# A change to a kernel

A Trainium2 kernel in raw Bass. Each change is traced through the code before it is run; then its result is given, and at the end why.

## The inputs

From the reference program:

~~~python
D_MODEL = 1024
BATCH = 1
SEQ = 256
DEPTH = 2
A_HEAD_DIM = 64
A_HEADS = D_MODEL // A_HEAD_DIM
DILATED_PAIRS = ((128, 1), (512, 4), (2048, 16))
DBLK = 128
MLA_HEADS = D_MODEL // 64
Q_RANK = 3 * D_MODEL // 8
KV_RANK = D_MODEL // 4
NOPE_DIM = 64
ROPE_DIM = 32
QK_DIM = NOPE_DIM + ROPE_DIM
V_DIM = 64
QBLK = 128
ROPE_THETA = 10000.0
N_EXPERTS = 64
N_GROUPS = 8
TOPK_GROUPS = 4
TOP_K = 6
EXPERT_DIM = D_MODEL // 4
SHARED_DIM = D_MODEL // 4
ROUTED_SCALE = 2.5
EXPERT_BLOCK = 256
NORM_EPS = 1e-6
kernel_name = 'yoco_dilated_mla_moe_adaln_block'
_drawn_inputs = setup_inputs
def setup_inputs(seed: int = 0) -> dict:
    key = jax.random.key(seed)
    ks = jax.random.split(key, 40)
    ctr = [0]
    def nxt():
        ctr[0] += 1
        return ks[ctr[0] - 1]
    f32 = jnp.float32
    D = D_MODEL
    n_a, n_b = _layer_split()
    def w(shape, fan_in, scale=1.0):
        return jax.random.normal(nxt(), shape, f32) * (scale * fan_in ** -0.5)
    def gain(shape):
        return 1.0 + 0.05 * jax.random.normal(nxt(), shape, f32)
    def small(shape, s):
        return s * jax.random.normal(nxt(), shape, f32)
    x = jax.random.normal(nxt(), (BATCH, SEQ, D), f32)
    c = jax.random.normal(nxt(), (BATCH, D), f32)
    pos = (jnp.arange(SEQ, dtype=jnp.int32)[None, :]
           + jax.random.randint(nxt(), (BATCH, 1), 0, 64, dtype=jnp.int32))
    return {
        'x': x, 'c': c, 'pos': pos,
        'ada_w': w((DEPTH, D, 6 * D), D, 0.5),
        'ada_b': small((DEPTH, 6 * D), 0.05),
        'norm1_g': gain((DEPTH, D)),
        'norm2_g': gain((DEPTH, D)),
        'a_w_qkv': w((n_a, D, 3 * A_HEADS * A_HEAD_DIM), D),
        'a_q_norm': gain((n_a, A_HEAD_DIM)),
        'a_k_norm': gain((n_a, A_HEAD_DIM)),
        'a_w_o': w((n_a, A_HEADS * A_HEAD_DIM, D), A_HEADS * A_HEAD_DIM),
        'kv_ada_w': w((D, 2 * D), D, 0.5),
        'kv_ada_b': small((2 * D,), 0.05),
        'kv_norm_g': gain((D,)),
        'kv_w_down': w((D, KV_RANK + ROPE_DIM), D),
        'kv_latent_norm': gain((KV_RANK,)),
        'kv_w_uk': w((KV_RANK, MLA_HEADS * NOPE_DIM), KV_RANK),
        'kv_w_uv': w((KV_RANK, MLA_HEADS * V_DIM), KV_RANK),
        'kv_k_norm': gain((QK_DIM,)),
        'b_w_dq': w((n_b, D, Q_RANK), D),
        'b_q_latent_norm': gain((n_b, Q_RANK)),
        'b_w_uq': w((n_b, Q_RANK, MLA_HEADS * QK_DIM), Q_RANK),
        'b_q_norm': gain((n_b, QK_DIM)),
        'b_w_o': w((n_b, MLA_HEADS * V_DIM, D), MLA_HEADS * V_DIM),
        'moe_w_router': w((DEPTH, D, N_EXPERTS), D),
        'moe_router_bias': small((DEPTH, N_EXPERTS), 0.01),
        'moe_w_gate_up': w((DEPTH, N_EXPERTS, D, 2 * EXPERT_DIM), D),
        'moe_w_down': w((DEPTH, N_EXPERTS, EXPERT_DIM, D), EXPERT_DIM),
        'moe_shared_gate_up': w((DEPTH, D, 2 * SHARED_DIM), D),
        'moe_shared_down': w((DEPTH, SHARED_DIM, D), SHARED_DIM),
    }
def setup_inputs(seed=0):
    import zlib
    import numpy as np
    out = dict(_drawn_inputs(seed))
    spreads = {}
    factors = {'kv_norm_g': 4.284,
     'kv_latent_norm': 3.358,
     'kv_k_norm': 5.584,
     'b_q_latent_norm': 4.97,
     'b_q_norm': 7.57}
    for name, (base, spread) in spreads.items():
        noise = np.random.default_rng([zlib.crc32(name.encode()), seed]).standard_normal(out[name].shape)
        drawn = base * np.exp(spread * noise) if base else spread * noise
        out[name] = __import__('jax').numpy.asarray(drawn.astype(out[name].dtype))
    for name, factor in factors.items():
        out[name] = (out[name] * factor).astype(out[name].dtype)
    return out
~~~

## The kernel

This version passes the check below. Parts that the changes do not touch are left out, as marked.

~~~python
import itertools
from contextlib import ExitStack
import numpy as np
import concourse.bass as bass
from concourse import mybir
P = 128
F32 = mybir.dt.float32
F32R = mybir.dt.float32r
I32 = mybir.dt.int32
ALU = mybir.AluOpType
ACT = mybir.ActivationFunctionType
AX_X = mybir.AxisListType.X
N = 256
NT = N // P
D = 1024
KT = D // P
H = 16
# ... lines 18 to 42 left out
SC = 3 * P
PASSES, PARTS, RANK_OF = [], [], []
# ... lines 45 to 54 left out
        for s0 in range(0, width, tile):
# ... lines 56 to 76 left out
NP = len(PASSES)
# ... lines 78 to 167 left out
def build(nc: bass.Bass, t: dict, out: bass.AP):
    with ExitStack() as ctx:
        sems = {}
        def sem(name):
            if name not in sems:
                sems[name] = ctx.enter_context(nc.semaphore(name))
            return sems[name]
        def sb(name, shape, dt=F32, scope=ctx):
            return scope.enter_context(nc.sbuf_tensor(name, shape, dt))
        bank = [ctx.enter_context(nc.psum_tensor(f"bank{i}", [P, 512], F32)) for i in range(8)]
# ... lines 178 to 197 left out
        mod = sb("mod", [P, 2 * 48 + 16])
# ... lines 199 to 203 left out
        def const(name, rows=P):
            return cst[0:rows, CO[name][0]:CO[name][1]]
        def col(name, i=0, n=1, rows=P):
            return vcol[0:rows, VR[name][0] + i:VR[name][0] + i + n]
# ... lines 208 to 210 left out
        with ExitStack() as att:
# ... lines 212 to 219 left out
            ada_row = sb("ada_row", [P, 512], scope=att)
# ... lines 221 to 232 left out
                pT_sb = sb("pT_sb", [P, 4, SC], scope=heads)
# ... lines 234 to 303 left out
        def rows_loads():
            loads_a, loads_b = [], []
            for name in ("ada_b", "norm1_g", "norm2_g", "kv_ada_b", "kv_norm_g", "b_q_latent_norm", "kv_latent_norm"):
# ... lines 307 to 329 left out
                chunk(("ada", g, k), src.rearrange("(p k) n -> p k n", k=KT)[:, k:k + 1, j * ADA:(j + 1) * ADA], 1, ADA)
        ADA_IN_WO = (3, 5)
        ADA_TURN = {1: 4, 2: 5, 6: 6, 3: 7, 4: 8, 5: 9}
# ... lines 333 to 340 stand in the diff
            ada_chunks(g, 0, KT)
        for l in range(2):
            if l == 1:
# ... lines 344 to 427 left out
        ada_0 = [ring_pair(0), ring_pair(2), as_block(w_gu_1[1]), as_block(kT)]
        qkv_rows = [qkv_w[j // 2][:, :, :].rearrange("p k n -> p (k n)")[:, (j % 2) * CH:(j % 2 + 1) * CH]
                    .rearrange("p (k n) -> p k n", k=2) for j in range(4)]
        row_of = {g: late_row if g in ADA_IN_WO else ada_row for g in ADA_TURN}
# ... lines 432 to 444 left out
        def _(sp):
# ... lines 446 to 460 left out
            def gate_bias(l, g):
                c0 = (2 + 3 * g) * D
                sp.dma_start(gate[:, g, :], t["ada_b"][l:l + 1, c0:c0 + D].broadcast_to([P, D])).then_inc(sem("gate_in"), 16)
# ... lines 464 to 500 left out
            for l in range(2):
                if l == 0:
                    sp.dma_start(x[:, :, :], t["x"].rearrange("b (t p) d -> p (b t) d", p=P)).then_inc(sem("x_in"), 16)
                    for j in range(4):
                        by_p = t["ada_w"][0].rearrange("(p k) n -> p k n", k=KT)
                        for s in range(2):
                            sp.dma_start(ada_0[j][:, :, s, :], by_p[:, :, s * D + j * N:s * D + (j + 1) * N])\
                              .then_inc(sem(f"ada_0_in{j}"), 16)
# ... lines 509 to 521 left out
                    sp.wait_ge(sem("ada_0_used"), 1)
                    load_chunks(order[1:3])
                    sp.wait_ge(sem("ada_0_used"), 2)
# ... lines 525 to 556 left out
                else:
# ... lines 558 to 560 left out
                    sp.wait_ge(sem("row_sb"), PART_ROW + 1)
# ... lines 562 to 606 left out
                if l == 0:
# ... lines 608 to 610 left out
                    sp.wait_ge(sem("gu_done0"), 2 * (NP - 2))
# ... lines 612 to 616 left out
                sp.wait_ge(sem(f"gu_done{l}"), 2 * NP)
                sp.wait_ge(sem(f"down_done{l}"), 2 * NP)
                trips = sp.value_load(tab_i[0:1, ITEMS:ITEMS + 1], min_val=NP, max_val=NP + OVER // 2)
                with sp.If(trips > NP):
                    with sp.Fori(NP, trips) as p:
                        sp.wait_ge(sem(f"gu_done{l}"), 2 * p)
                        sp.wait_ge(sem(f"down_done{l}"), 2 * p)
                        for u in range(2):
                            e = sp.value_load(tab_i[0:1, bass.ds(2 * p + (E + u - 2 * NP), 1)], min_val=0, max_val=E - 1)
# ... lines 626 to 646 left out
        def _(pe):
# ... lines 648 to 653 left out
            def mm(o, a, b, first, last):
                return nc.tensor.matmul(o, a, b, start=first, stop=last)
            def tr(o, a, rows=P):
                return nc.tensor.transpose(o, a, const("ident")[0:rows, 0:rows])
            def fill(n, w=None, b=5):
                w = cst if w is None else w
                for _ in range(n):
                    mm(bank[b][:, 0:N], w[:, 0:P], w[:, 0:N], True, True)
            def ada_4_steps():
                for k in range(ADA_4_PE):
                    wait_between(pe, ADA_4_UNIT[k])
                    for q in range(4):
                        last = mm(bank[7][32 * q:32 * q + 1, :], csilu[:, k:k + 1], ada_4[k][:, q * 512:(q + 1) * 512], k == 0,
                                  k == ADA_4_PE - 1)
                last.then_inc(sem("ada_sums"), 1)
            def norm_transposes(n):
# ... lines 670 to 673 left out
                for j in range(4):
                    if j % 2 == 0:
                        pe.wait_ge(sem("xn_ready"), 2 * n + 1 + j // 2)
                    for kk in range(2):
                        for ti in range(NT):
# ... lines 679 to 688 stand in the diff
                pe.wait_ge(sem("gate_sb"), GATES_BY[g])
                if g == 4:
                    pe.wait_ge(sem("ada_4_used"), KT - ADA_4_PE)
# ... lines 692 to 696 left out
                for q in range(4):
                    last = mm(bank[7][32 * q:32 * q + 1, :], const("ones")[:, 0:1], sums[:, q * 512:(q + 1) * 512], True, True)
                last.then_inc(sem("ada_sums"), 1)
            def ada_steps(g, k0, k1):
                for k in range(k0, k1):
                    w = use(("ada", g, k))
                    for q in range(4):
                        last = mm(bank[7][32 * q:32 * q + 1, :], csilu[:, k:k + 1], w[:, 0, q * 512:(q + 1) * 512], k == 0,
                                  k == KT - 1)
                    used(("ada", g, k), last)
            def gate_half(n, half, b=7):
                g = GATE_GROUP[n]
                q = 2 * (n % 2) + half
                if n != 1:
                    pe.wait_ge(sem("mod_sb"), ADA_TURN[g] + 1)
                if n != 1 and b == 7:
                    pe.wait_ge(sem("gate_sb"), 2 * n + half)
                mm(bank[b][:, :], const("quarters")[:, q:q + 1].broadcast_to([P, P]), row_of[g][:, :], True, True)\
                    .then_inc(sem("gate_ps"), 1)
            def moe_modulation():
                freed(pe, ("ada", 5, KT - 1))
                for m in range(KT):
                    last = mm(bank[5][:, m:m + 1], acc[:, m * P:(m + 1) * P], const("ones")[:, 0:1], True, True)
                last.then_inc(sem("ada_ps"), 1)
                pe.wait_ge(sem("x_part"), 9)
                for half, b in enumerate((7, 6)):
                    mm(bank[b][:, :], const("ones"), acc[:, D + half * 512:D + (half + 1) * 512], True, True)\
                        .then_inc(sem("gate_ps"), 1)
            def attention(l, q_of, k_of):
                heads, pairs = H * l, H // 2 * l
                def scores(g):
                    if g >= 2:
                        pe.wait_ge(sem("s_ready"), heads + 2 * g - 2)
                    elif l == 1 and g == 1:
                        pe.wait_ge(sem("mT_act"), 8)
                        pe.wait_ge(sem("mT_dve"), 8)
                    for c0, c1, kn in ((0, P, P), (P, SC, N)):
                        for h in (2 * g, 2 * g + 1):
                            last = mm(bank[h % 4][:, c0:c1], q_of(h)[:, c0:c0 + P], k_of(h)[:, 0:kn], True, True)
# ... lines 736 to 739 left out
                        pe.wait_ge(sem("pT_sb"), heads + h - 1)
                    for c in range(3):
                        last = tr(bank[4 + h % 2][:, c * P:(c + 1) * P], p_sb[:, h % 4, c * P:(c + 1) * P])
                    last.then_inc(sem("pT_ps"), 1)
                def values(g):
                    pe.wait_ge(sem("pT_sb"), heads + 2 * g + 2)
                    if g >= 1:
                        pe.wait_ge(sem("o_sb"), pairs + g)
                    for q, c, ti in ((0, 0, 0), (1, 1, 0), (1, 2, 1)):
                        for u, h in enumerate((2 * g, 2 * g + 1)):
                            last = mm(bank[6][u * HD:(u + 1) * HD, q * P:(q + 1) * P], v_sb[:, ti, h * HD:(h + 1) * HD],
# ... lines 751 to 761 left out
                for g in range(H // 2 + 3):
                    if g < H // 2:
                        scores(g)
                        if l == 0 and g == 1:
                            ada_columns(2, 4)
# ... lines 767 to 771 left out
                        if l == 1 and g == 1:
                            pe.wait_ge(sem("diag"), 1)
                            for half in range(2):
                                mm(bank[6 + half][:, :], const("ones"), diag[:, 4 * half:4 * half + 4, :]
                                   .rearrange("p k n -> p (k n)"), True, True).then_inc(sem("gate_ps"), 1)
# ... lines 777 to 784 stand in the diff
                    if 2 <= g < H // 2 + 2:
                        p_transposes(2 * g - 4)
                        if l == 0 and g == 2:
                            ada_steps(6, 1, 3)
                            pe.wait_ge(sem("gate_sb"), 4)
                        p_transposes(2 * g - 3)
# ... lines 791 to 797 stand in the diff
                for c in range(1, 4):
                    if c < 3:
                        w = use(("wo", l, c))
                    else:
                        pe.wait_ge(sem("wo_in"), 16 * (l + 1))
                        w = wo_last
                    for ti in range(NT):
                        for k in range(KT):
                            last = mm(bank[WO_BANK[c]][:, ti * N:(ti + 1) * N], hT[:, k, ti * P:(ti + 1) * P], w[:, k, :],
                                      k == 0, k == KT - 1)
                    if c < 3:
# ... lines 809 to 811 left out
                if l == 0:
                    ada_sums(3)
                    fill(2)
                    ada_columns(3)
                else:
                    moe_modulation()
            def experts(l):
# ... lines 819 to 833 left out
                def shared_gate_up(j, f, b):
                    w = use(("sgu", l, j))
                    for k in range(KT):
                        last = mm(bank[b][:, f * N:(f + 1) * N], w[:, k, f * P:(f + 1) * P], hT[:, k, :], k == 0, k == KT - 1)
# ... lines 838 to 843 left out
                mm(bank[4][:, 0:E], const("tri"), chosen[:, 0, :], True, True)
                mm(bank[4][:, E:2 * E], const("ones"), chosen[:, 0, :], True, False)
                mm(bank[4][:, E:2 * E], const("tri"), chosen[:, 1, :], False, True).then_inc(sem("ranks"), 1)
                for ti in range(NT):
                    mm(bank[5][0:E, 0:E], const("ones")[:, 0:E], chosen[:, ti, :], ti == 0, ti == NT - 1)
                for ti in range(NT):
                    last = mm(bank[5][0:E, E:E + 1], chosen[:, ti, :], const("ones")[:, 0:1], ti == 0, ti == NT - 1)
                last.then_inc(sem("ranks"), 1)
                shared_gate_up(0, 1, 6)
                def gather_half(i, half, banks=(4, 7)):
                    pe.wait_ge(sem(f"sel_ready{l}"), i + 1)
                    for kk in range(4):
                        o = bank[banks[kk // 2]][:, (kk % 2) * N:(kk % 2 + 1) * N]
                        for ti in range(NT):
                            for h in (h_hi, h_lo):
                                last = mm(o, h[:, ti, 4 * half + kk, :], sel[:, ti, :], ti == 0 and h is h_hi,
                                          ti == NT - 1 and h is h_lo)
                    last.then_inc(sem(f"gath_done{l}"), 1)
                def gather_pair(p):
                    pe.wait_ge(sem(f"sel_ready{l}"), p - (NP - NP // 2 - 1))
# ... lines 864 to 869 left out
                def gate_up(p, halves=(0, 1)):
                    if p >= 3:
                        pe.wait_ge(sem(f"st_ready{l}"), p)
                    for half in halves:
                        pe.wait_ge(sem(f"xg_ready{l}"), 1 + half if p == 0 else 2 * (p // 2) + 2)
                        for j in positions(p):
                            wait_unit(pe, l, ("gu", j, half))
                        for kk in range(KT // 2):
                            k = half * KT // 2 + kk
                            for c0, w, j, _ in PASSES[p]:
                                c = P * (p % 2) + c0
                                last = mm(bank[GU_BANK[p]][c0:c0 + w, :], xg[l][p // 2 % 2][:, k, c:c + w],
                                          gu_half(l, j, half)[:, kk, :], k == 0, k == KT - 1)
                        last.then_inc(sem(f"gu_done{l}"), 1)
# ... lines 884 to 939 left out
                def residual():
                    for ti in range(NT):
                        for half in range(2):
                            nc.tensor.matmul(bank[2 * ti + half][:, :], const("ident"), x[:, ti, half * 512:(half + 1) * 512],
# ... lines 944 to 949 left out
                mm(bank[1][0:1, 0:E], const("row")[0:E, :], hot[:, :], True, True).then_inc(sem("tables_ps"), 1)
                gate_up(0)
# ... lines 952 to 959 left out
                mm(bank[1][0:E, 128:131], const("tri")[0:E, 0:E], flag[:, 0:3], True, False)
                mm(bank[1][0:E, 129:131], const("ones")[0:E, 0:E], flag[:, 0:2], False, False)
                mm(bank[1][0:E, 130:131], const("ones")[0:E, 0:E], flag[:, 0:1], False, True)
                mm(bank[1][0:1, 132:133], flag[:, 3:4], const("ones")[0:E, 0:1], True, True).then_inc(sem("tables_ps"), 1)
                gate_up(1, (0,))
                pe.wait_ge(sem("tables_sb"), 3 * l + TABT_SB)
                for r in range(2):
                    for ti in range(NT):
                        last = mm(bank[0][:, (2 * r + ti) * E:(2 * r + ti + 1) * E], rtT[:, r, ti * P:(ti + 1) * P], hot[:, :],
                                  True, True)
                last.then_inc(sem("tables_ps"), 1)
                gate_up(1, (1,))
# ... lines 972 to 979 left out
                def over_slots(ti):
                    o = bank[5][:, 256 + ti * OVER:256 + (ti + 1) * OVER]
                    mm(o, rtT[:, 0, ti * P:(ti + 1) * P], onehot[:, 4, :], True, False)
                    mm(o, const("ones")[0:E, :], onehot[:, 3, :], False, True)
# ... lines 984 to 991 left out
                over_slots(1)
                for ti in range(NT):
# ... lines 994 to 999 stand in the diff
                for p in range(2, NP):
                    if p == SHARED_UP:
# ... lines 1002 to 1008 stand in the diff
                    scatter(p)
                    if p == NP - 1:
                        gate_up(p, (1,))
                    middle(p)
                    if p < NP - 2:
# ... lines 1014 to 1022 left out
                trips = pe.value_load(tab_i[0:1, ITEMS:ITEMS + 1], min_val=NP, max_val=NP + OVER // 2)
                with pe.If(trips > NP):
                    with pe.Fori(NP, trips) as p:
# ... lines 1026 to 1029 left out
                        pe.wait_ge(sem(f"over_in{l}"), 64 * p - 64 * (NP - 1))
                        for k in range(KT):
                            for u in range(2):
                                last = mm(bank[5][u * C:(u + 1) * C, :], xg[l][0][:, k, u * C:(u + 1) * C],
# ... lines 1034 to 1036 left out
                        weights_transposed(p - (NP - NP // 2 - 1), 0)
                        pe.wait_ge(sem(f"hhT_sb{l}"), p + 1)
                        for half in range(2):
                            for f in range(2):
                                for u in range(2):
                                    last = mm(bank[6 + half][u * C:(u + 1) * C, :], hhT[:, f, u * C:(u + 1) * C],
# ... lines 1043 to 1045 left out
            def first_transposes(j):
                if j == 3:
                    pe.wait_ge(sem("hT_dve"), 1)
                for kk in range(2):
                    for ti in range(NT):
# ... lines 1051 to 1072 stand in the diff
                pe.wait_ge(sem(f"qkv_in{j}"), 16)
                for c in cs:
                    for ti in range(NT):
                        for k in range(2):
                            last = nc.tensor.matmul(bank[c][:, ti * N:(ti + 1) * N], hT[:, 2 * j + k, ti * P:(ti + 1) * P],
                                                    qkv_rows[j][:, k, c * N:(c + 1) * N], start=j == 0 and ti == 0 and k == 0,
                                                    stop=j == 3 and k == 1, skip_group_check=True)
                    if j == 3:
                        last.then_inc(sem("qkv_ps"), 1)
                    elif c == 3:
                        last.then_inc(sem("qkv_rows_used"), 1)
            pe.wait_ge(sem("bank_zero"), 2)
            fill(12, gate_all[:, 0, :])
            pe.wait_ge(sem("const_in"), 16)
            pe.wait_ge(sem("rows_in"), 16 * len(ROWS_A))
# ... lines 1088 to 1094 stand in the diff
            for j in range(1, 3):
                first_transposes(j)
            fill(1, b=3)
            for j in range(4):
# ... lines 1099 to 1111 stand in the diff
            def qk_transposes(c):
                pe.wait_ge(sem("qkv_sb"), c + 1)
                if c >= 2:
# ... lines 1115 to 1120 left out
            for c in range(4, 12):
# ... lines 1122 to 1126 left out
                for ti in range(NT):
                    for k in range(KT):
                        last = mm(bank[QKV_BANK[c % 5]][:, ti * N:(ti + 1) * N], hT[:, k, ti * P:(ti + 1) * P], w[:, k, :],
# ... lines 1130 to 1133 left out
                if c == 8:
                    ada_columns(1)
# ... lines 1136 to 1149 left out
            def down_half(name, j, src, b, n):
                w = use((name, 1, j))
                for ti in range(NT):
                    for kk in range(KT // 2):
                        last = mm(bank[b + ti][:, 0:n], src[:, j * KT // 2 + kk, ti * P:(ti + 1) * P], w[:, kk, :],
                                  j == 0 and kk == 0, j == 1 and kk == KT // 2 - 1)
                used((name, 1, j), last)
            def up_row(src, w, kn, n, ti, banks):
                for half, b in enumerate(banks):
                    for k in range(kn):
                        last = mm(bank[b][:, 0:n], src[:, k, ti * P:(ti + 1) * P], w[:, k, half * n:(half + 1) * n],
# ... lines 1161 to 1166 left out
            pe.wait_ge(sem("row_sb"), PART_ROW + 1)
# ... lines 1168 to 1224 left out
        def _(act):
# ... lines 1226 to 1228 left out
            def copy(o, i, **kw):
                return nc.scalar.activation(o, i, ACT.Copy, **kw)
# ... lines 1231 to 1264 left out
            def ada_rows(g):
# ... lines 1266 to 1269 left out
                copy(row_of[g][:, :], bank[7][:, :]).then_inc(sem("row_sb"), 1)
            def norm(n, outs):
# ... lines 1272 to 1275 left out
                for a, s0, dst in outs:
                    for j in (1, 3):
                        act.wait_ge(sem("xT_ps"), 4 * n + j + 1)
                        for kk in range(2):
                            k = 2 * j + kk
                            last = nc.scalar.activation(dst[:, k, :], bank[j][:, kk * N:(kk + 1) * N], ACT.Identity,
                                                        bias=mod[:, s0 + k:s0 + k + 1], scale=amp[:, a, k:k + 1])
                        last.then_inc(sem("hT_act"), 1)
            def attention(l):
                heads, pairs = H * l, H // 2 * l
                def exponentials(g):
                    if g < H // 2:
                        for h in (2 * g, 2 * g + 1):
                            act.wait_ge(sem("s_ready"), heads + h + 1)
                            if h >= 4:
                                act.wait_ge(sem("pT_ps"), heads + h - 3)
                            for ti, (c0, c1) in enumerate(((0, P), (P, SC))):
                                last = nc.scalar.activation(p_sb[:, h % 4, c0:c1], s_sb[:, h % 4, c0:c1], ACT.Exp,
                                                            bias=nmax[:, h, ti:ti + 1], accum_out=lsum[:, h, ti:ti + 1])
                            last.then_inc(sem("p_ready"), 1)
                def turned(g):
                    if 2 <= g < H // 2 + 2:
                        if g >= 4:
                            act.wait_ge(sem("o_ps"), pairs + g - 3)
                        for h in (2 * g - 4, 2 * g - 3):
                            act.wait_ge(sem("pT_ps"), heads + h + 1)
                            copy(pT_sb[:, h % 4, :], bank[4 + h % 2][:, 0:SC]).then_inc(sem("pT_sb"), 1)
                def output(g):
                    if g >= 3:
                        act.wait_ge(sem("o_ps"), pairs + g - 2)
                        copy(hT[:, g - 3, :], bank[6][:, 0:N]).then_inc(sem("o_sb"), 1)
                for g in range(H // 2 + 3):
                    if l == 0 and g == 7:
                        ada_rows(6)
                    if l == 1 and g == 2:
                        for half in range(2):
                            act.wait_ge(sem("gate_ps"), 4 + half + 1)
                            copy(gate[:, 0, half * 512:(half + 1) * 512], bank[6 + half][:, :]).then_inc(sem("gate_sb"), 1)
# ... lines 1314 to 1317 left out
            def experts(l):
# ... lines 1319 to 1321 left out
                for j in range(4):
                    act.wait_ge(sem("h_ps"), 4 * l + j + 1)
                    copy(interleaved(h_hi, j), in_order(bank[j])).then_inc(sem("h_act"), 1)
                def gathered(i, half, banks=(4, 7)):
                    act.wait_ge(sem(f"gath_done{l}"), 2 * i + half + 1)
                    for b in (1, 0):
                        k = 4 * half + 2 * b
                        last = copy(xg[l][i % 2][:, k:k + 2, :].rearrange("p k c -> p (k c)"), bank[banks[b]][:, :])
# ... lines 1330 to 1335 left out
                def y_high(p):
                    for half in range(2):
                        c = slice(half * 512, (half + 1) * 512)
                        act.wait_ge(sem(f"y_gated{l}"), 2 * p + 1 + half)
                        copy(y_hi[:, c], bank[6 + half][:, :]).then_inc(sem(f"y_act{l}"), 1)
# ... lines 1341 to 1348 left out
                for p in range(NP):
# ... lines 1350 to 1354 left out
                    elif p == 1:
                        gathered(1, 1, (4, 3))
                    elif p < NP - 2:
# ... lines 1358 to 1361 left out
                trips = act.value_load(tab_i[0:1, ITEMS:ITEMS + 1], min_val=NP, max_val=NP + OVER // 2)
                with act.If(trips > NP):
                    with act.Fori(NP, trips) as p:
                        act.wait_ge(sem(f"gath_done{l}"), p + 1)
                        for b, k in ((7, 4), (4, 0)):
                            last = copy(xg[l][0][:, k:k + 4, 0:P], bank[b][:, :].rearrange("p (k c) -> p k c", c=P))
                        last.then_inc(sem(f"xg_ready{l}"), 1)
                        silu(p, 5)
                        y_high(p)
                if l == 1:
                    for half in range(2):
# ... lines 1373 to 1380 stand in the diff
                    act.wait_ge(sem("angles"), 1)
                    for a in range(2):
                        last = nc.scalar.activation(sincos[:, a, :, :], ang[:, 2 + a, :, :], ACT.Sin)
                    last.then_inc(sem("sines"), 1)
                if c < 8:
# ... lines 1386 to 1390 left out
                    nc.scalar.activation(srt[:, c, :], ssq[:, c, :], ACT.Sqrt, bias=eps_c, scale=1.0 / HD)\
                        .then_inc(sem("srt"), 1)
                if c >= 4:
# ... lines 1394 to 1396 left out
                    if b < 4:
                        copy(qT[:, 2 * b:2 * b + 2, :].rearrange("p k n -> p (k n)"), src, scale=qk_gain[:, 0:1])\
                            .then_inc(sem("qkT_sb"), 1)
                    else:
                        copy(kT[:, 2 * b - 8:2 * b - 6, :].rearrange("p k n -> p (k n)"), src).then_inc(sem("qkT_sb"), 1)
# ... lines 1402 to 1408 left out
            copy(ada_row[:, :], bank[7][:, :]).then_inc(sem("row_sb"), 1)
# ... lines 1410 to 1414 left out
            nc.scalar.activation(small[:, 14:16], small[:, 8:10], ACT.Sqrt, bias=eps_c, scale=1.0 / KVR)\
                .then_inc(sem("lat_rt"), 1)
            act.wait_ge(sem("latT_ps"), 1)
            for kk in range(2):
                last = copy(lat_kvT[:, kk, :], bank[0][:, kk * N:(kk + 1) * N], scale=col("kv_latent_norm", kk))
# ... lines 1420 to 1423 left out
            nc.scalar.activation(small[:, 16:18], small[:, 10:12], ACT.Sqrt, bias=eps_c, scale=1.0 / QR)\
                .then_inc(sem("lat_rt"), 1)
            act.wait_ge(sem("latT_ps"), 2)
            for kk in range(3):
                last = copy(lat_qT[:, kk, :], bank[1 + kk // 2][:, (kk % 2) * N:(kk % 2 + 1) * N],
                            scale=col("b_q_latent_norm", kk))
# ... lines 1430 to 1436 left out
            def qk_root(n):
                act.wait_ge(sem("qk_ss"), n + 1)
                r = slice(0, 32) if n == 0 else slice(8 * n - 8, 8 * n)
                nc.scalar.activation(hs_row(3 if n == 0 else 2)[:, r], hs_row(1 if n == 0 else 0)[:, r], ACT.Sqrt, bias=eps_c,
# ... lines 1441 to 1443 left out
            for j in range(4):
                act.wait_ge(sem("uq_ps"), j + 1)
                heads = slice(4 * j, 4 * j + 4)
                for ti in range(NT):
                    copy(q_sb[:, ti, heads, :], bank[2 * (j % 2) + ti][:, 0:QW].rearrange("p (h d) -> p h d", d=QK))\
# ... lines 1449 to 1456 left out
            for ti in range(NT):
                copy(v_sb[:, ti, 512:1024], bank[4 + 2 * ti + 1][:, :]).then_inc(sem("up_act"), 1)
            for g in range(8):
                act.wait_ge(sem("mT_ps"), 2 * g + 1)
                copy(qT[0:QK, 2 * g:2 * g + 2, :].rearrange("p k n -> p (k n)"), bank[(0, 1, 0, 1, 0, 1, 4, 6)[g]][0:QK, :], scale=qk_gain[0:QK, 1:2])\
# ... lines 1462 to 1466 left out
        def _(dve):
            V = ["dve", 0, dve]
            v = nc.vector
            def after(name):
                freed(dve, name)
            def flat(a):
# ... lines 1473 to 1482 stand in the diff
                                           op1=ALU.mult).then_inc(sem("amp"), 1)
            def gate_half(n, half, b=7):
                dve.wait_ge(sem("gate_in"), 16 * min(2 * (n // 2 + 1), 3))
# ... lines 1486 to 1501 left out
            def ada_4_step(k):
# ... lines 1503 to 1506 left out
                elif k == ADA_4_ACC:
# ... lines 1508 to 1529 left out
            def norm(n, outs):
                if n == 1:
                    dve.wait_ge(sem("ada_sums"), SUMS_TURN[3])
                    v.tensor_copy(row_of[3][:, :], bank[7][:, :]).then_inc(sem("row_sb"), 1)
                norm_scale(n)
                if n == 1:
                    modulation(3, 2, 56, col("norm1_g", 8, 8))
                if n == 3:
                    dve.wait_ge(sem("ada_ps"), ADA_TURN[5] + 1)
                    link(V, v.tensor_tensor(mod[:, 80:88], bank[5][:, 0:8], col("ada_b", 80, 8), ALU.add))
                    v.scalar_tensor_tensor(out=amp[:, 3, :], in0=mod[:, 80:88], scalar=1.0, in1=col("norm2_g", 8, 8), op0=ALU.add,
                                           op1=ALU.mult).then_inc(sem("amp"), 1)
                dve.wait_ge(sem("amp"), AMP_TURN[n])
                for a, s0, dst in outs:
                    for j in (0, 2):
                        dve.wait_ge(sem("xT_ps"), 4 * n + j + 1)
                        for kk in range(2):
                            k = 2 * j + kk
                            last = v.tensor_scalar(dst[:, k, :], bank[j][:, kk * N:(kk + 1) * N], amp[:, a, k:k + 1],
                                                   mod[:, s0 + k:s0 + k + 1], ALU.mult, ALU.add)
                        last.then_inc(sem("hT_dve"), 1)
            def attention(l):
                heads, pairs = H * l, H // 2 * l
                for g in range(H // 2 + 1):
                    if g == 1 and l == 0:
                        modulation(2, 1, 32, col("norm2_g", 0, 8), 4)
# ... lines 1556 to 1558 left out
                    if g < H // 2:
# ... lines 1560 to 1563 left out
                        if l == 0:
                            for h in both:
                                slope = float(np.exp2(np.float32(-8.0 * (h + 1) / H)))
                                last = v.scalar_tensor_tensor(out=s_sb[:, h % 4, :], in0=negrel[:, :], scalar=slope,
                                                              in1=bank[h % 4][:, 0:SC], op0=ALU.mult, op1=ALU.add)
                            link(V, last)
                        for h in both:
                            src, mask = (s_sb[:, h % 4, :], const("logcount")) if l == 0 else (bank[h % 4], const("causal"))
                            for ti, (c0, c1) in enumerate(((0, P), (P, SC))):
                                last = v.tensor_tensor_reduce(out=s_sb[:, h % 4, c0:c1], in0=src[:, c0:c1],
                                                              in1=mask[:, c0:c1], scale=1.0, scalar=-3e38, op0=ALU.add,
                                                              op1=ALU.max, accum_out=smax[:, h, ti:ti + 1])
                        link(V, last)
# ... lines 1577 to 1583 stand in the diff
                        link(V, v.reciprocal(rsum[:, 2 * g - 2:2 * g, :], lsum[:, 2 * g - 2:2 * g, :]))
                        for h in both:
                            for ti, (c0, c1) in enumerate(((0, P), (P, SC))):
                                last = v.tensor_scalar(p_sb[:, h % 4, c0:c1], p_sb[:, h % 4, c0:c1], rsum[:, h, ti:ti + 1],
# ... lines 1588 to 1603 left out
            def experts(l):
# ... lines 1605 to 1732 left out
                for p in range(NP):
# ... lines 1734 to 1738 left out
                    if p % 2 == 0:
                        weigh(p // 2)
                        if p + 2 < NP:
# ... lines 1742 to 1760 left out
                trips = dve.value_load(tab_i[0:1, ITEMS:ITEMS + 1], min_val=NP, max_val=NP + OVER // 2)
                with dve.If(trips > NP):
                    with dve.Fori(NP, trips) as p:
                        def of_pair(table):
                            return table[:, :, bass.ds(2 * p + (E - 2 * NP), 2)].unsqueeze(3).broadcast_to([P, NT, 2, C])
# ... lines 1766 to 1782 left out
            shift_scale = mod[:, 0:16].rearrange("p (s k) -> p s k", s=2)
            def block_sum(j):
                dve.wait_ge(sem("csilu"), 1)
                dve.wait_ge(sem(f"ada_0_in{j}"), 32)
                block = [ada_0[j][:, k, :, :].rearrange("p s n -> p (s n)") for k in range(KT)]
                link(V, v.tensor_scalar(ada_row[:, :], block[0], csilu[:, 0:1], None, ALU.mult))
                for k in range(1, KT):
                    ins = v.scalar_tensor_tensor(out=ada_row[:, :], in0=block[k], scalar=csilu[:, k:k + 1], in1=ada_row[:, :],
                                                 op0=ALU.mult, op1=ALU.add)
                    if k < KT - 1:
                        link(V, ins)
# ... lines 1794 to 1800 stand in the diff
                                col("ada_b", 0, 16).rearrange("p (s k) -> p s k", s=2)[:, :, ks], ALU.add).then_inc(sem("mod_sb"), 1)
                dve.wait_ge(sem("mod_sb"), j + 1)
                v.scalar_tensor_tensor(out=amp[:, 0, ks], in0=shift_scale[:, 1, ks], scalar=1.0, in1=col("norm1_g", 2 * j, 2),
# ... lines 1804 to 1806 left out
                for kk in range(2):
                    k = 2 * j + kk
                    last = v.tensor_scalar(hT[:, k, :], bank[XT_BANK[j]][:, kk * N:(kk + 1) * N], amp[:, 0, k:k + 1], mod[:, k:k + 1],
# ... lines 1810 to 1815 left out
            link(V, v.tensor_tensor(qk_gain[:, 0:1], col("a_q_norm"), col("a_k_norm"), ALU.mult))
            link(V, v.tensor_scalar(qk_gain[:, 0:1], qk_gain[:, 0:1], HD ** -0.5, None, ALU.mult))
            link(V, v.scalar_tensor_tensor(out=qk_gain[0:HD, 1:2], in0=col("b_q_norm", rows=HD), scalar=QK ** -0.5,
                                           in1=col("kv_k_norm", rows=HD), op0=ALU.mult, op1=ALU.mult))
# ... lines 1820 to 1823 left out
            for c in range(12):
                turns = iter(BY_DVE.get(c, ()))
                if c == 9:
                    modulation(1)
# ... lines 1828 to 1830 left out
                if c == 6:
# ... lines 1832 to 1835 left out
                    link(V, v.tensor_scalar(negrel[:, P:SC], pos_kf[:, :], pos_qf[:, 1:2], None, ALU.subtract))
                    for ti in range(NT):
                        link(V, v.tensor_scalar(ang[:, 0, ti, :], const("inv"), pos_qf[:, ti:ti + 1], None, ALU.mult))
# ... lines 1839 to 1946 left out
            for g in range(8):
                dve.wait_ge(sem("mT_ps"), 2 * g + 2)
                v.tensor_copy(flat(kT[0:QK, 2 * g:2 * g + 2, :]), bank[(2, 3, 2, 3, 2, 3, 5, 3)[g]][0:QK, :]).then_inc(sem("mT_dve"), 1)
                if g == 6:
                    modulation(4)
                    v.tensor_tensor(diag[:, :, :], const("ident").unsqueeze(1).broadcast_to([P, KT, P]),
                                    mod[:, 64:72].unsqueeze(2).broadcast_to([P, KT, P]), ALU.mult).then_inc(sem("diag"), 1)
                if g == 3:
                    dve.wait_ge(sem("ada_sums"), SUMS_TURN[4])
                    dve.wait_ge(sem("row_sb"), PART_ROW + 1)
                    v.tensor_tensor(ada_row[:, :], bank[7][:, :], ada_row[:, :], ALU.add).then_inc(sem("row_sb"), 1)
# ... lines 1958 to 1982 left out
~~~

## The check

Each version is built for the chip and then run in the instruction-level simulator with its race detector on. The run must end, and the outputs must be finite and agree with the reference within bounds. A version can fail by a data race, a semaphore race, a deadlock, NaN or inf, wrong values, a read of memory that it has not written, or a refusal by the build. The simulator fills memory that was never written with NaN and refuses most reads of bytes that still belong to an earlier tile.

## Change 1, to the kernel above

~~~diff
--- before.py
+++ after.py
@@ -333,8 +333,8 @@
         AMP_TURN = {1: 5, 2: 7, 3: 8}
         SUMS_TURN = {1: 1, 2: 2, 3: 3, 4: 5, 5: 6}
         PART_SUMS = 4
-        ROW_TURN = {1: 1, 2: 2, 6: 3, 3: 4, 4: 6, 5: 7}
-        PART_ROW = 5
+        ROW_TURN = {1: 2, 2: 3, 6: 4, 3: 5, 4: 7, 5: 8}
+        PART_ROW = 6
         GATES_BY = {1: 0, 2: 2, 6: 4, 4: 4, 3: 4, 5: 6}
         GATE_GROUP = (1, 2, 4, 5)
         for g in (1, 2, 6):
@@ -679,10 +679,10 @@
                             k = 2 * j + kk
                             last = tr(bank[j][:, kk * N + ti * P:kk * N + (ti + 1) * P], xn[:, ti, k * P:(k + 1) * P])
                     last.then_inc(sem("xT_ps"), 1)
-            def ada_columns(g, b=7):
+            def ada_columns(g, b=7, c0=0):
                 pe.wait_ge(sem("row_sb"), ROW_TURN[g] + 1)
                 for m in range(4):
-                    last = mm(bank[b][:, m:m + 13:4], row_of[g][:, m * P:(m + 1) * P], const("quarters"), True, True)
+                    last = mm(bank[b][:, c0 + m:c0 + m + 13:4], row_of[g][:, m * P:(m + 1) * P], const("quarters"), True, True)
                 last.then_inc(sem("ada_ps"), 1)
             def ada_sums(g):
                 pe.wait_ge(sem("mod_sb"), ADA_TURN[g])
@@ -777,8 +777,6 @@
                     if g == 3:
                         pe.wait_ge(sem("gate_sb"), 2 * l + 4)
                     if g == H // 2:
-                        if l == 0:
-                            pe.wait_ge(sem("mod_sb"), ADA_TURN[6] + 1)
                         first_output(0, 4)
                     if g == H // 2 + 1:
                         first_output(4, 5)
@@ -791,7 +789,7 @@
                     if g >= 3:
                         values(g - 3)
                     if l == 0 and g == 7:
-                        ada_columns(6)
+                        ada_columns(6, 4, SC)
                     if g == H // 2 + 1:
                         first_output(5, 6)
                 first_output(6, KT)
@@ -994,6 +992,7 @@
                     mm(bank[5][:, 320 + ti * OVER:320 + (ti + 1) * OVER], rtT[:, 1, ti * P:(ti + 1) * P], onehot[:, 4, :],
                        True, True)
                 mm(bank[5][0:1, 384:384 + OVER], const("row")[0:E, :], onehot[:, 4, :], True, True).then_inc(sem("tables_ps"), 1)
+                gate_up(2, (0,))
                 scatter(1, first=True)
                 pe.wait_ge(sem("table"), l + 1)
                 weights_transposed(1, P)
@@ -1002,7 +1001,9 @@
                         pe.wait_ge(sem(f"xg_ready{l}"), p + 2)
                         for f in range(FE // P):
                             shared_gate_up(1, f, 4)
-                    if p == NP - 1:
+                    if p == 2:
+                        gate_up(p, (1,))
+                    elif p == NP - 1:
                         gate_up(p, (0,))
                     else:
                         gate_up(p)
@@ -1051,22 +1052,24 @@
                         k = 2 * j + kk
                         last = tr(bank[XT_BANK[j]][:, kk * N + ti * P:kk * N + (ti + 1) * P], xn[:, ti, k * P:(k + 1) * P])
                 last.then_inc(sem("xT_ps"), 1)
-            def block_sums():
-                pe.wait_ge(sem("ada_0_in0"), 32)
+            def block_sums(j):
+                if j:
+                    pe.wait_ge(sem("mod_sb"), j)
+                pe.wait_ge(sem(f"ada_0_in{j}"), 32)
                 for k in range(2):
                     for q in range(4):
                         last = nc.tensor.matmul(bank[7][32 * q:32 * q + 1, :], csilu[:, 2 * q + k:2 * q + k + 1],
-                                                ada_0[0][:, 2 * q + k, :, :].rearrange("p s n -> p (s n)"), start=k == 0,
+                                                ada_0[j][:, 2 * q + k, :, :].rearrange("p s n -> p (s n)"), start=k == 0,
                                                 stop=k == 1, skip_group_check=True)
                 last.then_inc(sem("ada_0_used"), 1)
             def block_columns(j):
-                if j == 0:
-                    pe.wait_ge(sem("row_sb"), 1)
+                if j < 2:
+                    pe.wait_ge(sem("row_sb"), j + 1)
                 else:
                     pe.wait_ge(sem("ada_0_used"), j + 1)
                 for m in range(4):
                     last = mm(bank[7][:, m:m + 1], ada_row[:, m * P:(m + 1) * P],
-                              const("strips") if j == 0 else const("ones")[:, 0:1], True, True)
+                              const("strips") if j < 2 else const("ones")[:, 0:1], True, True)
                 last.then_inc(sem("ada_ps"), 1)
             def qkv_block(j, cs):
                 pe.wait_ge(sem("hT_dve"), j + 1)
@@ -1088,7 +1091,7 @@
             tr(bank[0][:, 0:P], rows_a[:, :]).then_inc(sem("vcol_ps"), 1)
             fill(5)
             pe.wait_ge(sem("csilu"), 1)
-            block_sums()
+            block_sums(0)
             pe.wait_ge(sem("xn_ready"), 2)
             first_transposes(0)
             block_columns(0)
@@ -1099,13 +1102,11 @@
                 qkv_block(j, (0,))
                 if j == 0:
                     first_transposes(3)
+                    block_sums(1)
                 qkv_block(j, (1, 2))
-                if j == 0:
-                    qkv_block(j, (3,))
                 if j < 3:
                     block_columns(j + 1)
-                if j > 0:
-                    qkv_block(j, (3,))
+                qkv_block(j, (3,))
             pe.wait_ge(sem("rows_b_in"), 16 * len(ROWS_B))
             nc.tensor.transpose(bank[5][:, 0:NROWS_B], rows_b[0:NROWS_B, :], const("ident")[0:NROWS_B, 0:NROWS_B])\
                 .then_inc(sem("vcol_ps"), 1)
@@ -1373,8 +1374,9 @@
                         act.wait_ge(sem("routed"), 4 * l + 2 * half + 2)
                         c = slice(half * 512, (half + 1) * 512)
                         copy(x[:, 1, c], bank[2 + half][:, :]).then_inc(sem("x_act"), 1)
-            act.wait_ge(sem("ada_0_used"), 1)
-            copy(ada_row[:, :], bank[7][:, :]).then_inc(sem("row_sb"), 1)
+            for j in range(2):
+                act.wait_ge(sem("ada_0_used"), j + 1)
+                copy(ada_row[:, :], bank[7][:, :]).then_inc(sem("row_sb"), 1)
             for c in range(12):
                 if c == 8:
                     ada_rows(1)
@@ -1473,10 +1475,10 @@
                 return a.rearrange("p a b -> p (a b)")
             v.memset(gate_all[:, 0, 0:N], 0.0).then_inc(sem("bank_zero"), 1)
             v.memset(bank[7][:, :], 0.0).then_inc(sem("bank_zero"), 1)
-            def modulation(g, a=None, s0=None, gain=None, b=7):
+            def modulation(g, a=None, s0=None, gain=None, b=7, c0=0):
                 bias = col("kv_ada_b", 0, 16) if g == 6 else col("ada_b", 16 * g, 16)
                 dve.wait_ge(sem("ada_ps"), ADA_TURN[g] + 1)
-                v.tensor_tensor(mod[:, 16 * g:16 * g + 16], bank[b][:, 0:16], bias, ALU.add).then_inc(sem("mod_sb"), 1)
+                v.tensor_tensor(mod[:, 16 * g:16 * g + 16], bank[b][:, c0:c0 + 16], bias, ALU.add).then_inc(sem("mod_sb"), 1)
                 dve.wait_ge(sem("mod_sb"), ADA_TURN[g] + 1)
                 if a is not None:
                     v.scalar_tensor_tensor(out=amp[:, a, :], in0=mod[:, s0:s0 + 8], scalar=1.0, in1=gain, op0=ALU.add,
@@ -1577,7 +1579,7 @@
                         v.tensor_scalar(nmax[:, 2 * g:2 * g + 2, :], smax[:, 2 * g:2 * g + 2, :], -1.0, None, ALU.mult)\
                             .then_inc(sem("s_ready"), 2)
                     if g == H // 2 and l == 0:
-                        modulation(6, 4, 104, col("kv_norm_g", 0, 8))
+                        modulation(6, 4, 104, col("kv_norm_g", 0, 8), 4, SC)
                     if g >= 1:
                         both = (2 * g - 2, 2 * g - 1)
                         dve.wait_ge(sem("p_ready"), heads + 2 * g)
@@ -1794,7 +1796,7 @@
                 ins.then_inc(sem("ada_0_used"), 1)
             for j in range(4):
                 ks = slice(2 * j, 2 * j + 2)
-                if j:
+                if j >= 2:
                     block_sum(j)
                 dve.wait_ge(sem("ada_ps"), j + 1)
                 v.tensor_tensor(shift_scale[:, :, ks], bank[7][:, 0:4].rearrange("p (s k) -> p s k", s=2),
~~~

### Trace

1. The hunks in order:
 - `ROW_TURN`, `PART_ROW`: the `row_sb` targets after the first rise by one.
 - `ada_columns` gains `c0`: a column offset in the PSUM bank.
 - Attention, `g == H // 2`: the `mod_sb` wait before `first_output(0, 4)` goes.
 - Attention, `g == 7`: `ada_columns(6)` moves from bank 7 to bank 4, columns from SC = 384.
 - Experts: `gate_up(2, (0,))` moves ahead of `scatter(1, first=True)`; the loop does half 1 at p = 2.
 - `block_sums(j)`, `block_columns(j)`: block 1 uses PE sums in bank 7 and `strips`.
 - PE head: `block_sums(0)`; then `block_sums(1)` after `first_transposes(3)`; `qkv_block(0, (3,))` follows `block_columns(1)`.
 - ScalarE copies bank 7 to `ada_row` twice.
 - VectorE: `modulation` gains `c0`; group 6 reads bank 4 at SC; `block_sum` runs only for j = 2, 3.

2. `ada_0_used` counts. PE makes 1 and 2, and VectorE's `block_sum(2)` and `block_sum(3)` make 3 and 4. Could 3 arrive before 2? VectorE at j = 1 waits `ada_ps` >= 2, which `block_columns(1)` raises after `row_sb` >= 2, which ScalarE raises after `ada_0_used` >= 2. The third increment is therefore ordered behind the second. SP's wait for 2 is now met when PE has finished reading `ada_0[1]`, so its release remains correct.

3. Bank 7 and `ada_row` in block 1. `block_sums(1)` waits `mod_sb` >= 1, so VectorE has read columns 0:4 of block 0. ScalarE's second copy overwrites `ada_row` after `ada_0_used` = 2; PE's reads in `block_columns(0)` precede that increment, and matmuls complete in order. `block_columns(1)` waits `row_sb` >= 2, so the copy has left bank 7. `block_sum(2)` overwrites `ada_row` only after `ada_ps` >= 2. Every handover closes.

4. Values of block 1. Rows 0, 32, 64 and 96 each receive two of the eight k terms, over 512 columns. Columns 0:4 of the other rows hold finite results of `block_columns(0)` rather than the initial zeros. Does `strips` ignore them? Its definition is left out, but its use beside `ones` fits a selector of those four rows. The operands have the shapes that VectorE used: `ada_0[j][:, k, :, :]`. Nothing printed contradicts the sum.

5. Could the start deadlock? ScalarE's second copy needs `block_sums(1)`, which follows `qkv_block(0, (0,))`. That needs `qkv_in0`, `hT_dve` = 1 and `ada_0_in1`. VectorE reaches `hT_dve` = 1 in its j = 0 trip without the second copy. SP's issue of `qkv_in0` is left out; the printed part shows its waits for `ada_0_used` 1 and 2. No cycle is visible.

6. `row_sb` numbering. The new copy makes value 2. Group 1 then waits 2 + 1 = 3, group 2 waits 4, group 6 waits 5, group 3 waits 6, the partial row waits 7 and group 4 waits 8. The visible partial-row waits use `PART_ROW + 1`, so they move together. `ada_ps` and `mod_sb` keep four block increments, and `ADA_TURN` starts at 4. The counts agree.

7. The new home of group 6. `bank[b][:, c0 + m:c0 + m + 13:4]` with c0 = 384 touches at most column 399, inside 512. Head transposes use columns 0:384, so no bytes overlap. The bank is the same, however. At PE's g = 7, `p_transposes(10)` writes `bank[4 + h % 2]` = bank 4, then `p_transposes(11)` writes bank 5, then `values(4)` runs, then `ada_columns(6, 4, SC)` writes bank 4.

8. Is ScalarE's read of head 10 finished by then? It is `copy(pT_sb[:, h % 4, :], bank[4 + h % 2][:, 0:SC])`, raising `pT_sb` to 11. `p_transposes(11)` waits for `heads + h - 1` = 10. `values(4)` waits `heads + 2 * g + 2` = 10, which covers heads 0 to 9. `ada_columns` waits `row_sb` >= 5, raised by `ada_rows(6)` at the start of ScalarE's g = 7 trip, and head 10 belongs to `turned(7)`, in that trip. None of the three waits reaches `pT_sb` = 11. PE's write at columns 384:400 and ScalarE's read of columns 0:384 in bank 4, on all four quadrants, have no order. The Trainium skill's PSUM page says that two engines in one bank and quadrant at once collide even at disjoint columns.

9. The other side of bank 4. VectorE's `modulation(6, 4, 104, ..., 4, SC)` at g = 8 reads bank 4 after `ada_ps`. PE's g = 8 runs `first_output(0, 4)` and then `p_transposes(12)`, which writes bank 4. The removed line was `pe.wait_ge(sem("mod_sb"), ADA_TURN[6] + 1)`; with it, PE would have held back until that read ended. The remaining `pT_sb` >= 11 wait concerns ScalarE alone, and head 12 was normalised in VectorE's g = 7 trip, before `modulation`. This pair is unordered too, although the intervening output matmuls give VectorE time.

10. Removing that wait for bank 7 itself is sound. `ada_columns(6, ...)` waits for `row_sb` = 5 after ScalarE has copied bank 7, and `first_output` follows on PE. Later bank-4 work from head 14 follows VectorE's g = 8 normalisation, so it also follows the read of group 6.

11. The expert move. `gate_up(2, (0,))` waits `xg_ready` >= 4 and its weights, with no `st_ready` wait because p < 3. It now also precedes `pe.wait_ge(sem("table"), l + 1)`, directly after results were written into bank 5. If `GU_BANK[2]` were 5, it would overwrite those tables before VectorE is shown to have read them. The definition of `GU_BANK` is left out, so this stays open. ScalarE's order around `gathered(1, 1, (4, 3))` is also partly left out. Accumulation from half 0 to half 1 is intact: k = 0 starts and k = 7 stops, unless the intervening work uses that bank.

12. Weighing. The block-1 handover and the renumbering close. The printed fault is bank 4: ScalarE's read of head 10 against PE's `ada_columns(6)` comes first, then VectorE's read against the transposes of head 12. Bytes are disjoint, so a check by bytes alone would let it through, and an overlap in time is not certain. As a bank conflict, it is the likeliest failure; the expert reordering adds an unresolved risk of the same kind. The forecast is a data race through a PSUM bank conflict, with considerable room for a pass.

Verdict before the run: it fails with a data race (chance of passing: 45 in 100).

### Result

The version failed with a data race.

~~~text
PsumBankConflict: PSUM bank conflict (core 0): PE WRITE(bank4) and the earlier Activation READ(bank4) both use PSUM bank 4, partitions 0-31, and nothing orders them: the earlier instruction is Activation instruction #83 and engine PE is only synchronized with Activation instructions through #82.
Prior Instruction I-9620 : ACT Activation wait:S[pT_ps]>=11 out=[dt.float32@pT_sb_set+768:[[1536, 128], [1, 384]]] in=[dt.float32@bank4_set:[[512, 128], [1, 384]], 0, 1, 0] func=ActivationFunctionType.Copy  update:S[pT_sb]++1
Current Instruction I-4488 :  PE Matmult wait:S[row_sb]>=5 out=[dt.float32@bank4_set+384:[[512, 128], [4, 4]]] in=[dt.float32@cst_set+256:[[1433, 128], [1, 4]], dt.float32@ada_row_set:[[512, 128], [1, 128]]] start_tensor_calc=True stop_tensor_calc=True tile_size=(128, 128) tile_position=(0, 0) 
~~~

## Trying a fix

Step 8 found it: Activation #83, I-9620, copies head 10 and raises `pT_sb` to 11; PE's I-4488, waiting for `row_sb` >= 5, is the group 6 write at column 384. PE must wait for `pT_sb` >= 11. Step 9's pair also needs the `mod_sb` wait before `p_transposes(12)`.

~~~diff
--- before.py
+++ after.py
@@ -779,4 +779,6 @@
                     if g == H // 2:
                         first_output(0, 4)
+                        if l == 0:
+                            pe.wait_ge(sem("mod_sb"), ADA_TURN[6] + 1)
                     if g == H // 2 + 1:
                         first_output(4, 5)
@@ -790,4 +792,5 @@
                         values(g - 3)
                     if l == 0 and g == 7:
+                        pe.wait_ge(sem("pT_sb"), 11)
                         ada_columns(6, 4, SC)
                     if g == H // 2 + 1:
~~~

The first wait orders ScalarE's head 10 read before PE's write; the second orders VectorE's group 6 read before head 12's transposes. Both transposes that ScalarE's g = 7 trip needs, and the `ada_ps` increment that `modulation` needs, are issued before the respective waits, so neither should deadlock. No semaphore count changes. The main risk is the early `gate_up(2, (0,))`, whose bank and neighbouring ScalarE order rest on left-out lines; this fault could have hidden a conflict there. Chance of passing: 77 in 100.

The patched version passed the check.

The run confirms that the reported pair is ordered and that neither wait deadlocks; the patched version was not run on a chip. The `pT_sb` wait cures the reported conflict. The `mod_sb` wait had no run of its own, and its need rests partly on left-out waits. It gives up the overlap of `modulation(6, ...)` with `p_transposes(12)`, while `first_output(0, 4)` stays free and group 6 stays in bank 4.

## Why change 1 failed

The deciding rule is in the message and on the Trainium skill's PSUM page: engines are kept apart by bank and quadrant, so disjoint columns do not help. The earlier kernel put group 6 in bank 7, away from the head transposes, so neither the write nor VectorE's read shared a bank with them.

A run on the chip can go wrong if the accesses overlap: the PSUM page measured collisions at disjoint columns, with wrong reads. That overlap was not run here.

The trace in hindsight. The forecast before the first run was right, and step 8 decided it.

Step 9's second pair was reported by no run. The patched version orders it, and the waits left out of `p_transposes` and `first_output` limit the need for that to likely.

Step 4 assumed what `strips` selects, step 5 lacked part of the load code, step 10 lacked the first output's bank, and step 11 left `GU_BANK` open. The patched version leaves the block 1 sums and the early `gate_up(2, (0,))` as the change wrote them and passes, so those doubts are settled for the simulator.

To carry over. When a result is moved into unused columns of a PSUM bank that another engine may still be emptying in the same quadrants, check that the write is ordered after that engine's reads issued before it and that the next write there is ordered after the new read, by a direct wait or through a chain of waits; separate columns order nothing.
